# A change to a kernel

A Trainium2 kernel in Tile. Each change is traced through the code before it is run; then its result is given, and at the end why.

## The inputs

From the reference program:

~~~python
D_MODEL = 1024
BATCH = 1
SEQ = 2048
DEPTH = 1
GRID_W = 64
CTX_LEN = 256
HEAD_DIM = 64
ATTN_WIDTH = D_MODEL // 2
N_Q_HEADS = ATTN_WIDTH // HEAD_DIM
N_KV_HEADS = N_Q_HEADS // 4
Q_PER_KV = N_Q_HEADS // N_KV_HEADS
KV_WIDTH = N_KV_HEADS * HEAD_DIM
WINDOW = 128
BLOCK = 128
ROPE_BASE = 10000.0
RWKV_WIDTH = D_MODEL // 2
RWKV_HEAD_DIM = 64
RWKV_HEADS = RWKV_WIDTH // RWKV_HEAD_DIM
DECAY_LORA = 32
ICLR_LORA = 32
GATE_LORA = 96
RWKV_IN_WIDTH = 3 * RWKV_WIDTH + DECAY_LORA + ICLR_LORA + GATE_LORA
SHORT_CONV = 3
N_BRANCHES = 2
IN_WIDTH = ATTN_WIDTH + 2 * KV_WIDTH + RWKV_IN_WIDTH + N_BRANCHES * D_MODEL
D_FF = 4 * D_MODEL
N_MOD = 6
NORM_EPS = 1e-6
LNX_EPS = 1e-5 * RWKV_HEAD_DIM
IN_SPLITS = [ATTN_WIDTH, ATTN_WIDTH + KV_WIDTH, ATTN_WIDTH + 2 * KV_WIDTH,
             ATTN_WIDTH + 2 * KV_WIDTH + RWKV_IN_WIDTH]
kernel_name = "hybrid_gqa_rwkv7_dit_block"
_drawn_inputs = setup_inputs
def setup_inputs(seed: int = 0) -> dict:
    key = jax.random.key(seed)
    ks = iter(jax.random.split(key, 32))
    def nrm(shape, s):
        return jax.random.normal(next(ks), shape, jnp.float32) * s
    D = D_MODEL
    L = DEPTH
    conv_base = jnp.asarray([0.25, 1.0, 0.25], jnp.float32)[None, :, None]
    return {
        "x": nrm((BATCH, SEQ, D), 1.0),
        "c": nrm((BATCH, D), 1.0),
        "ctx": nrm((BATCH, CTX_LEN, D), 1.0),
        "c_ctx": nrm((D,), 1.0),
        "w_ada": nrm((L, D, N_MOD * D), 0.5 * D ** -0.5),
        "b_ada": nrm((L, N_MOD * D), 0.02),
        "norm1_g": 1.0 + nrm((L, D), 0.05),
        "w_in": nrm((L, D, IN_WIDTH), D ** -0.5),
        "sink": nrm((L, N_Q_HEADS), 0.5),
        "conv_w": conv_base + nrm((L, SHORT_CONV, RWKV_IN_WIDTH), 0.05),
        "decay_w0": nrm((L, 2, RWKV_WIDTH), 0.5),
        "decay_w2": nrm((L, 2, DECAY_LORA, RWKV_WIDTH), DECAY_LORA ** -0.5),
        "iclr_a0": nrm((L, 2, RWKV_WIDTH), 0.5),
        "iclr_a2": nrm((L, 2, ICLR_LORA, RWKV_WIDTH), ICLR_LORA ** -0.5),
        "gate_g2": nrm((L, GATE_LORA, RWKV_WIDTH), GATE_LORA ** -0.5),
        "k_k": 1.0 + nrm((L, RWKV_WIDTH), 0.1),
        "k_a": 1.0 + nrm((L, RWKV_WIDTH), 0.1),
        "r_k": nrm((L, RWKV_HEADS, RWKV_HEAD_DIM), 0.1),
        "lnx_w": 1.0 + nrm((L, RWKV_WIDTH), 0.05),
        "lnx_b": nrm((L, RWKV_WIDTH), 0.02),
        "w_branch_attn": nrm((L, ATTN_WIDTH, D), ATTN_WIDTH ** -0.5),
        "w_branch_rwkv": nrm((L, RWKV_WIDTH, D), RWKV_WIDTH ** -0.5),
        "w_out": nrm((L, D, D), D ** -0.5),
        "norm2_g": 1.0 + nrm((L, D), 0.05),
        "w_mlp_up": nrm((L, D, D_FF), D ** -0.5),
        "w_mlp_down": nrm((L, D_FF, D), D_FF ** -0.5),
        "norm_f_g": 1.0 + nrm((D,), 0.05),
    }
def setup_inputs(seed=0):
    import zlib
    import numpy as np
    out = dict(_drawn_inputs(seed))
    spreads = {}
    factors = {'ctx': 5.159,
     'norm1_g': 3.713,
     'sink': 8.0,
     'decay_w0': 3.491,
     'decay_w2': 3.727,
     'k_k': 200.0,
     'k_a': 3.036,
     'lnx_w': 64.0,
     'lnx_b': 200.0,
     'norm2_g': 8.0}
    for name, (base, spread) in spreads.items():
        noise = np.random.default_rng([zlib.crc32(name.encode()), seed]).standard_normal(out[name].shape)
        drawn = base * np.exp(spread * noise) if base else spread * noise
        out[name] = jnp.asarray(drawn.astype(out[name].dtype))
    for name, factor in factors.items():
        out[name] = (out[name] * factor).astype(out[name].dtype)
    return out
~~~

## The kernel

This version passes the check below. Parts that the changes do not touch are left out, as marked.

~~~python
from contextlib import ExitStack
import concourse.bass as bass
import concourse.tile as tile
from concourse import mybir
from concourse._compat import with_exitstack
F32 = mybir.dt.float32
F32R = mybir.dt.float32r
BF16 = mybir.dt.bfloat16
AF = mybir.ActivationFunctionType
ALU = mybir.AluOpType
AX = mybir.AxisListType
PSUM = bass.MemoryType.PSUM
DRAM = bass.MemoryType.DRAM
P = 128
D = 1024
KC = D // P
SEQ = 2048
CTX = 256
T = CTX + SEQ
H = 8
NP = 4
C = 64
NCH = T // C
W = 256
NW = T // W
CW = W // C
# ... lines 27 to 29 left out
O_G1, O_G2, O_B, O_CONV, O_W0, O_A0, O_KK, O_KA, O_RK, O_LW, O_LB, N_PP = (
    0, 8, 16, 64, 64 + 45, 64 + 53, 64 + 61, 64 + 65, 64 + 69, 64 + 73, 64 + 77, 64 + 81)
C_ID, C_MA, C_BLK, C_SEL, C_RST, C_HS, C_LB, C_DL, C_KS, C_ZERO, N_CC = (
    0, 128, 256, 384, 896, 1152, 1154, 1282, 1286, 1288, 1289)
GL8R, GBL = 1280, 256
THIRDS = (((0, 256), (256, 512)), ((768, 384), (1152, 384)), ((1536, 384), (1920, 384)))
@with_exitstack
def tile_hybrid_block(ctx: ExitStack, tc: tile.TileContext, io: dict, out: bass.AP, dbg=None, stop=99):
    nc = tc.nc
    act, dve, pool, pe, sp = nc.scalar, nc.vector, nc.gpsimd, nc.tensor, nc.sync
    dram = ctx.enter_context(tc.tile_pool(name="dram", bufs=1, space=DRAM))
    u_d = dram.tile([14, P, T], F32, name="u_d")
    q_d = dram.tile([NP, P, SEQ], F32, name="q_d")
# ... lines 43 to 49 stand in the diff
    bon_d = dram.tile([NP, P, SEQ], F32, name="bon_d")
    sg_d = dram.tile([96, SEQ], F32, name="sg_d")
    const = ctx.enter_context(tc.tile_pool(name="const", bufs=1))
    pp = const.tile([P, N_PP], F32, name="pp")
    sp.dma_start(out=pp, in_=io["pp"])
    cc = const.tile([P, N_CC], F32, name="cc")
    sp.dma_start(out=cc, in_=io["cc"])
    ident = cc[:, C_ID:C_ID + P]
    expo = const.tile([P, 16], F32, name="expo")
    pool.memset(expo, -0.5)
    p12 = ExitStack()
    keep = p12.enter_context(tc.tile_pool(name="keep", bufs=1))
    pc = keep.tile([P, 2, NP, NCH], F32, name="pc")
    vtok = keep.tile([P, T // P, P], F32, name="vtok")
    mod1 = const.tile([P, 2, KC, 2], F32, name="mod1")
    mod2 = const.tile([P, 4, KC], F32, name="mod2")
    def col(o, n=1):
        return pp[:, o:o + n]
    hw0 = const.tile([P, 8], F32, name="hw0")
    dve.tensor_scalar(out=hw0, in0=col(O_W0, 8), scalar1=0.5, scalar2=None, op0=ALU.mult)
    ha0 = const.tile([P, 8], F32, name="ha0")
    dve.tensor_scalar(out=ha0, in0=col(O_A0, 8), scalar1=0.5, scalar2=None, op0=ALU.mult)
    hkk = const.tile([P, 4], F32, name="hkk")
    dve.tensor_scalar(out=hkk, in0=col(O_KK, 4), scalar1=-0.5, scalar2=None, op0=ALU.mult)
    kab = const.tile([P, 4], F32, name="kab")
    dve.tensor_scalar(out=kab, in0=col(O_KA, 4), scalar1=0.5, scalar2=None, op0=ALU.mult)
    kaa = const.tile([P, 4], F32, name="kaa")
    dve.tensor_scalar(out=kaa, in0=col(O_KA, 4), scalar1=-0.5, scalar2=1.0, op0=ALU.mult, op1=ALU.add)
    def dump(name, ap):
        if dbg and name in dbg:
            sp.dma_start(out=dbg[name], in_=ap)
    sil = const.tile([P, KC, 2], F32, name="sil")
    cin = const.tile([P, KC, 2], F32, name="cin")
    sp.dma_start(out=cin, in_=io["cT"])
    act.activation(sil, cin, AF.Tanh, scale=0.5)
# ... lines 85 to 102 stand in the diff
    dump("mod1", mod1)
    p1 = ExitStack()
    hpool = p1.enter_context(tc.tile_pool(name="hT", bufs=1))
    xpool = p1.enter_context(tc.tile_pool(name="xin", bufs=4))
    wpool = p1.enter_context(tc.tile_pool(name="w1", bufs=2))
    epool = p1.enter_context(tc.tile_pool(name="ev", bufs=2))
    prep = p1.enter_context(tc.tile_pool(name="prep", bufs=1))
    acc = p1.enter_context(tc.tile_pool(name="acc", bufs=3, space=PSUM))
    trp = p1.enter_context(tc.tile_pool(name="trp", bufs=2, space=PSUM))
    prp = p1.enter_context(tc.tile_pool(name="prp", bufs=3, space=PSUM))
    def rstd_of(pl, x, tag, ss=None, sqtag=None, sqbufs=1):
        sq = pl.tile([P, D], BF16, name=f"sq_{tag}", tag=sqtag or f"sq_{tag}", bufs=sqbufs)
        if ss is None:
# ... lines 116 to 120 left out
    def split_w(pl, src, n, tag, hb, lb):
        lo = pl.tile([P, n], F32R, name=f"lo_{tag}", bufs=lb)
        hi = pl.tile([P, n], F32R, name=f"hi_{tag}", bufs=hb)
        return hi, lo
    def norm_block(t0, n, tag):
        hi = hpool.tile([P, KC, n], F32R, name=f"hh_{t0}", tag=f"hh{tag}")
        lo = hpool.tile([P, KC, n], F32R, name=f"hl_{t0}", tag=f"hl{tag}")
        xs = []
        for i in range(n // P):
            t = t0 + i * P
            x = xpool.tile([P, D], F32, name="x")
            src = io["ctx"][t:t + P] if t < CTX else io["x"][t - CTX:t - CTX + P]
# ... lines 133 to 150 left out
    def load_w(kind, c0, m):
        lo = wpool.tile([P, KC, P], F32R, name="w_lo")
        hi = wpool.tile([P, KC, P], F32R, name="w_hi")
        raw = wpool.tile([P, KC, P], F32, name="w_raw", bufs=2)
# ... lines 155 to 172 left out
        sp.dma_start(out=cs[:, :, :n], in_=io["rope"][:, :, l0:l0 + n])
        sw = epool.tile([P, 512], F32, name="sw")
        for qd in range(4):
# ... lines 176 to 183 left out
    def project(blocks, hs, gs):
        for kind, g, c0, m in gs:
            wh, wl = load_w(kind, c0, m)
            for (t0, n), (hh, hl) in zip(blocks, hs):
# ... lines 188 to 193 left out
                if kind == "u":
                    st = epool.tile([P, 512], F32, name="st", bufs=3)
                    act.activation(st[:m, :n], ps[:m, :n], AF.Copy)
                    sp.dma_start(out=u_d[g, :m, t0:t0 + n], in_=st[:m, :n])
                elif kind == "k":
                    st = epool.tile([P, 512], F32, name="st", bufs=3)
                    if isc:
                        act.activation(st[:, :n], ps[:, :n], AF.Copy)
                    else:
                        rope(ps, t0, n, st[:, :n])
                    sp.dma_start(out=k_d[:, t0:t0 + n], in_=st[:, :n])
                elif kind == "v":
                    st = epool.tile([P, 512], F32, name="st", bufs=3)
                    act.activation(st[:, :n], ps[:, :n], AF.Copy)
                    tp = trp.tile([P, 512], F32, name="tr")
                    for i in range(n // P):
                        pe.transpose(tp[:, i * P:(i + 1) * P], st[:, i * P:(i + 1) * P], ident)
                    act.activation(vtok[:, t0 // P:t0 // P + n // P, :].rearrange("p a b -> p (a b)"),
                                   tp[:, :n], AF.Copy)
                elif kind == "q":
                    st = epool.tile([P, 512], F32, name="st", bufs=3)
                    rope(ps, t0, n, st[:, :n])
                    sp.dma_start(out=q_d[g, :, l0:l0 + n], in_=st[:, :n])
                else:
                    st = epool.tile([P, 512], F32, name="st", bufs=3)
                    act.activation(st[:, :n], ps[:, :n], AF.Tanh, scale=0.5)
                    sp.dma_start(out=g_d[g, :, l0:l0 + n], in_=st[:, :n])
    lora = []
    for nm in ("decay_w2", "iclr_a2"):
        wr = hpool.tile([96, 2, 512], F32R, name=f"{nm}_r")
        raw = wpool.tile([P, KC, P], F32, name="lraw", tag="w_raw", bufs=2)
        raw = raw[:96].rearrange("p (d a) n -> p d (a n)", d=2)
        for j in range(3):
            sp.dma_start(out=raw[32 * j:32 * j + 32], in_=io[nm].rearrange("d r n -> r d n"))
        act.activation(wr, raw, AF.Copy)
        dve.tensor_tensor(out=wr[64:96], in0=raw[64:96], in1=wr[64:96].bitcast(F32), op=ALU.subtract)
        lora.append(wr)
    def conv(dst, src, g, m, tmp_tag):
        o = O_CONV + 3 * g
        n = dst.shape[-1]
        act.activation(dst, src[:, 1:1 + n], AF.Copy, scale=pp[:m, o + 1:o + 2])
        dve.scalar_tensor_tensor(out=dst, in0=src[:, 0:n], scalar=pp[:m, o:o + 1], in1=dst, op0=ALU.mult, op1=ALU.add)
        dve.scalar_tensor_tensor(out=dst, in0=src[:, 2:2 + n], scalar=pp[:m, o + 2:o + 3], in1=dst,
                                 op0=ALU.mult, op1=ALU.add)
    def halo(t0):
        lo = t0 == 0 or t0 == CTX
        hi = t0 + W == CTX or t0 + W == T
# ... lines 241 to 251 left out
    def ch(ap):
        return ap.rearrange("p (c t) -> p c t", t=C)
    def prepare(t0):
        isc = t0 < CTX
        l0 = t0 - CTX
        c0 = t0 // C
        ul = prep.tile([96, 3, W + 2], F32, name="ul")
        nl = 2 if isc else 3
        to, fr = span(ul[:, :nl], t0)
# ... lines 261 to 274 left out
        if not isc:
# ... lines 276 to 278 left out
            dve.tensor_scalar(out=sg, in0=sg, scalar1=0.5, scalar2=0.5, op0=ALU.mult, op1=ALU.add)
            sp.dma_start(out=sg_d[:, l0:l0 + W], in_=sg)
        rkv = []
        ssp = prp.tile([P, W // P, H], F32, name="ss_ps", tag="prp")
        for p in range(NP):
            u3 = prep.tile([P, 3, W + 2], F32, name="u3", bufs=2)
            to, fr = span(u3, t0)
            sp.dma_start(out=u3[:, :, to], in_=u_d[p:12:NP, :, fr].rearrange("j p t -> p j t"))
            x3 = prep.tile([P, 3, W], F32, name="x3", bufs=4)
            for j in range(3):
                conv(x3[:, j], u3[:, j], 4 * j + p, P, "x3")
            sq = prep.tile([P, W], F32, name="ksq", bufs=1)
            act.activation(sq, x3[:, 1], AF.Square, scale=col(O_KK + p))
            for i in range(W // P):
# ... lines 293 to 298 stand in the diff
        snp = prp.tile([H, W], F32, name="snt_ps", tag="prp")
        for i in range(W // P):
            pe.transpose(snp[:, i * P:(i + 1) * P], sn[:, i, :], ident)
        snt = prep.tile([H, W], F32, name="snt")
        act.activation(snt, snp, AF.Copy)
        bon = None if isc else prep.tile([P, NP, W], F32, name="bon")
        for cpl in range(NP // 2):
            nkk, kss = [], []
            for p in (2 * cpl, 2 * cpl + 1):
                nb = prp.tile([P, W], F32, name="nb_ps", tag="prp")
                pe.matmul(nb, cc[:H, C_SEL + p * P:C_SEL + (p + 1) * P], snt, start=True, stop=True)
                kk = prep.tile([P, W], F32, name="kk", bufs=3)
                dve.scalar_tensor_tensor(out=kk, in0=rkv[p][:, 1], scalar=hkk[:, p:p + 1], in1=nb, op0=ALU.mult,
                                         op1=ALU.mult)
                nkk.append(kk)
# ... lines 314 to 320 stand in the diff
                    i = d * NP + p
                    r, k, v = rkv[p][:, 0], rkv[p][:, 1], rkv[p][:, 2]
                    kk, ks = nkk[e], kss[e]
                    zz = prp.tile([P, 2, W], F32, name="zz_ps", tag="prp")
                    for j in range(2):
                        pe.matmul(zz[:, j], lora[j][:, d, p * P:(p + 1) * P], xw[j], start=True, stop=True)
                    lam = prep.tile([P, W], F32, name="lam", bufs=2)
                    act.activation(ch(lam), o(ch(zz[:, 0])), AF.Tanh, scale=0.5, bias=hw0[:, i:i + 1])
                    ta = prep.tile([P, W], F32, name="ta", bufs=2)
                    act.activation(ch(ta), o(ch(zz[:, 1])), AF.Tanh, scale=0.5, bias=ha0[:, i:i + 1])
                    pool.tensor_scalar(out=lam, in0=lam, scalar1=C1, scalar2=C1, op0=ALU.mult, op1=ALU.add)
                    cum = prep.tile([P, W], F32, name="cum", bufs=2)
                    dve.tensor_tensor_scan(out=cum, data0=cc[:, C_RST:C_RST + W], data1=lam, initial=0.0,
                                           op0=ALU.mult, op1=ALU.add)
                    ep = prep.tile([P, CW, C + 1], F32, name="ep", bufs=2)
                    pool.memset(ep[:, :, 0:1], 1.0)
                    act.activation(ep[:, :, 1:], ch(cum), AF.Exp)
# ... lines 338 to 347 stand in the diff
                    dve.tensor_scalar(out=ta, in0=ta, scalar1=kab[:, p:p + 1], scalar2=kaa[:, p:p + 1], op0=ALU.mult,
                                      op1=ALU.add)
                    kd = ks if d == 0 else ta
                    dve.tensor_tensor(out=ch(kd), in0=ch(ta), in1=o(ch(k)), op=ALU.mult)
                    dve.tensor_tensor(out=bk[:, :, e, 1], in0=ch(kd), in1=ch(em), op=ALU.mult)
# ... lines 353 to 360 stand in the diff
                for e in range(2):
                    p = 2 * cpl + e
                    ks = kss[e]
                    dve.scalar_tensor_tensor(out=ks, in0=rkv[p][:, 0], scalar=col(O_RK + p), in1=ks, op0=ALU.mult,
                                             op1=ALU.mult)
                    bp = prp.tile([P, W], F32, name="bon_ps", tag="prp")
                    pe.matmul(bp, cc[:, C_BLK:C_BLK + P], ks, start=True, stop=True)
                    dve.tensor_tensor(out=bon[:, p], in0=bp, in1=rkv[p][:, 2], op=ALU.mult)
        if not isc:
            sp.dma_start(out=bon_d[:, :, l0:l0 + W].rearrange("a p t -> p a t"), in_=bon)
    ready = ((0, 1), (2, 3, 4), (8, 7, 6, 5))
    def norms(blocks):
        return [norm_block(t0, n, "a" if i == 0 else "b") for i, (t0, n) in enumerate(blocks)]
    hs = norms(THIRDS[0])
    for i, wins in enumerate(ready):
        project(THIRDS[i], hs, groups[:20])
        old = hs
        if i + 1 < len(THIRDS):
            hs = norms(THIRDS[i + 1])
        for w in wins:
            prepare(w * W)
        if THIRDS[i][0][0] >= CTX + GL8R:
# ... lines 383 to 389 stand in the diff
        return
    p2 = ExitStack()
    rp = p2.enter_context(tc.tile_pool(name="rp", bufs=2))
    ap_ = p2.enter_context(tc.tile_pool(name="attn", bufs=1))
    chp = p2.enter_context(tc.tile_pool(name="chp", bufs=1, space=PSUM))
    gap = p2.enter_context(tc.tile_pool(name="gates", bufs=1))
    gtp = p2.enter_context(tc.tile_pool(name="gtp", bufs=1, space=PSUM))
    grp = p2.enter_context(tc.tile_pool(name="grp", bufs=1, space=PSUM))
    auxp = p2.enter_context(tc.tile_pool(name="auxp", bufs=1, space=PSUM))
    atp = p2.enter_context(tc.tile_pool(name="atp", bufs=2, space=PSUM))
    oup = p2.enter_context(tc.tile_pool(name="oup", bufs=1, space=PSUM))
    WS = 2
    NWIN = NCH // WS
    NU = 2 * WS * NP
# ... lines 404 to 438 stand in the diff
        sp.dma_start(out=tn, in_=io["eye"])
        tmp = rp.tile([P, 144], F32, name="itmp", bufs=1)
        for k in range(31, 0, -1):
# ... lines 442 to 451 stand in the diff
            r = slice(qd * 32, qd * 32 + 32)
            o = qd % 2 * 32
            dve.transpose(out=st[r, :, o:o + 32].rearrange("p u (b e) -> p b e u", e=2),
                          in_=tn[r].rearrange("p b (e u) -> p b e u", e=2))
        t11 = rp.tile([P, NU, 32], F32, name="t11", bufs=1)
        for h in range(2):
            r = slice(h * C, h * C + 32)
            dve.transpose(out=t11[r], in_=st[r, :, 0:32])
        yp = bank(grp, "yp", "gr").rearrange("p (u t) -> p u t", u=NU)
# ... lines 461 to 467 stand in the diff
            act.activation(ys[r], yp[r], AF.Copy)
        zp = bank(grp, "zp", "gr").rearrange("p (u t) -> p u t", u=NU)
        for u in range(NU):
            for h in range(2):
                r = slice(h * C + 32, h * C + C)
                pe.matmul(zp[h * C:h * C + 32, u], ys[r, u], st[r, u, 32:64], start=True, stop=True,
                          tile_position=(h * C + 32, h * C))
        for h in range(2):
# ... lines 476 to 552 stand in the diff
        if i < (NCH - NCC) // 2:
            act.activation(ysb, src, AF.Copy)
        else:
            yo = rp.tile([P, NP, C], F32, name="yo", bufs=1)
            sp.dma_start(out=yo, in_=y_d[lc])
# ... lines 558 to 567 stand in the diff
    sp.dma_start(out=sinkb, in_=io["sink"].partition_broadcast(P))
    dve.tensor_scalar(out=nsink, in0=sinkb, scalar1=-1.0, scalar2=None, op0=ALU.mult)
    amask = ap_.tile([P, 2, P], BF16, name="amask")
    idb4 = ap_.tile([P, NP, P], BF16, name="idb4")
    for a in range(NP):
        dve.tensor_copy(idb4[:, a], ident)
    am = ap_.tile([P, 2, P], F32, name="am", tag="pT", bufs=3)
    sp.dma_start(out=am, in_=io["amask"])
    dve.tensor_copy(amask, am)
    lb = ap_.tile([P, P], F32R, name="lb")
    dve.tensor_copy(lb, cc[:, C_LB:C_LB + P])
    HB = NB // 4
    KN = CTX + (HB + 2) * P
    kA = ap_.tile([P, 2, KN], F32R, name="kA")
    kB = ap_.tile([P, 2, KN], F32R, name="kB")
# ... lines 583 to 587 left out
    def load_k(at, t0, n):
        for g in range(2):
            for o in range(0, n, 512):
                m = min(512, n - o)
                raw = ap_.tile([P, 512], F32, name="kraw", tag="pT", bufs=3)
# ... lines 593 to 605 left out
    def attention(n):
        qB, rr = qBs[n % 2], rrs[n % 2]
        qA = ap_.tile([P, 2, NP, P], F32R, name="qA", bufs=1)
        qraw = ap_.tile([P, 2, NP, P], F32, name="qraw", bufs=1)
# ... lines 610 to 616 left out
        lo = max(n - 1, 0)
        hi = min(n + 2, NB)
# ... lines 619 to 624 left out
        for g in range(2):
            for a in range(NP):
                h = g * NP + a
                sc = [bank(atp, f"sc{i}", "at") for i in range(2)]
                for i, (k0, kn) in enumerate(spans):
                    pe.matmul(sc[i][:, :kn], qA[:, g, a], kA[:, g, k0:k0 + kn], start=True, stop=False,
                              skip_group_check=True)
                    pe.matmul(sc[i][:, :kn], qB[0:C, g, a], kB[0:C, g, k0:k0 + kn], start=False, stop=True,
                              skip_group_check=True)
                if n > 0:
                    pe.matmul(sc[0][:, 0:P], idb4[:, 0], amask[:, 0], start=False, stop=True, skip_group_check=True)
                if n < NB - 1:
                    pe.matmul(sc[0][:, nk - P:nk], idb4[:, 0], amask[:, 1], start=False, stop=True,
                              skip_group_check=True)
# ... lines 639 to 643 left out
                for i, (k0, kn) in enumerate(spans):
                    pr = ap_.tile([P, 384], BF16, name="pr", bufs=2)
# ... lines 646 to 665 left out
        for b in range(nblk):
# ... lines 667 to 669 left out
            for g in range(2):
# ... lines 671 to 677 left out
                t = ap_.tile([P, NP, P], F32, name="pT", bufs=3)
                act.activation(t, sT, AF.Exp, scale=-1.0)
                pT.append(t)
            for g in range(2):
                pe.matmul(op[hh[g]], vtok[:, vb, hh[g]], pT[g], start=(b == 0), stop=(b == nblk - 1))
        bc = bank(atp, "bc", "at")
        pe.matmul(bc, lb[0:32 + H], rr[0:32 + H], start=True, stop=True)
        bs = ap_.tile([P, NP, P], F32, name="bs", tag="atmp", bufs=1)
        act.activation(bs, bc, AF.Copy)
# ... lines 687 to 705 stand in the diff
        return hi, lo
    def load_h(t0):
        hi = gap.tile([P, KC, GBL], F32R, name="gh")
        lo = gap.tile([P, KC, GBL], F32R, name="gl")
        for k in range(0, KC, 2):
            raw = gap.tile([P, 2, GBL], F32, name="graw", bufs=2)
            sp.dma_start(out=raw, in_=h_d[:, k:k + 2, t0:t0 + GBL])
            act.activation(hi[:, k:k + 2], raw, AF.Copy)
            pool.tensor_tensor(out=lo[:, k:k + 2], in0=raw, in1=hi[:, k:k + 2].bitcast(F32), op=ALU.subtract)
        return hi, lo
    def gate(t0, g, hi, lo):
        wh, wl = load_gw(groups[20 + g][2])
        ps = bank(gtp, "gt", "gt")
        gemm(ps, wh, wl, hi, lo, P, GBL)
        ob = gap.tile([P, GBL], F32, name="gob", bufs=2)
# ... lines 721 to 745 stand in the diff
                gate(t0, g, *hs)
    p2.close()
    p12.close()
    dump("y", y_d); dump("ya", ya_d)
    if stop <= 2:
        return
    x1_d = dram.tile([SEQ, D], F32, name="x1_d")
    TB = 512
    dve.scalar_tensor_tensor(out=mod2[:, 2], in0=mod2[:, 2], scalar=1.0, in1=col(O_G2, KC), op0=ALU.add, op1=ALU.mult)
    late = ctx.enter_context(tc.tile_pool(name="late", bufs=1))
    gbc = late.tile([P, 2, D], F32, name="gbc")
    p3 = ExitStack()
    mw = p3.enter_context(tc.tile_pool(name="mw", bufs=1))
    mp = p3.enter_context(tc.tile_pool(name="mp", bufs=2))
    mps = p3.enter_context(tc.tile_pool(name="mps", bufs=4, space=PSUM))
# ... lines 761 to 775 left out
    for k in range(KC):
        raw = mp.tile([P, D], F32, name="x1t", bufs=1)
        sp.dma_start(out=raw, in_=w_out[:, k])
# ... lines 779 to 781 left out
    sp.dma_start(out=g2, in_=io["gate_g2"])
# ... lines 783 to 786 left out
    def load_branch(b, j):
        lo = mp.tile([P, NP, P], F32R, name=f"br_lo{b}", bufs=2)
        hi = mp.tile([P, NP, P], F32R, name=f"br_hi{b}", bufs=2)
        raw = mp.tile([P, NP, P], F32, name="br_raw", tag="btile")
# ... lines 791 to 800 left out
    def rwkv_out(tb):
        t0 = tb * TB
# ... lines 803 to 824 left out
        sp.dma_start(out=sgt, in_=sg_d[:, t0:t0 + TB])
        yh = mp.tile([P, NP, TB], F32R, name="yr_h", bufs=1)
        yl = mp.tile([P, NP, TB], F32R, name="yr_l", bufs=1)
        for p in range(NP):
# ... lines 829 to 833 left out
            bt = mp.tile([P, TB], F32, name="btile")
# ... lines 835 to 841 left out
    for tb in range(SEQ // TB):
        t0 = tb * TB
# ... lines 844 to 847 left out
        sp.dma_start(out=yar, in_=ya_d[:, :, t0:t0 + TB].rearrange("a p t -> p a t"))
# ... lines 849 to 876 left out
                tt = mp.tile([P, 512], F32, name="wt")
# ... lines 878 to 885 left out
    hp = p4.enter_context(tc.tile_pool(name="h2", bufs=1))
    fw = p4.enter_context(tc.tile_pool(name="fw", bufs=2))
# ... lines 888 to 892 left out
    sp.dma_start(out=gfb, in_=io["gf"].partition_broadcast(P))
# ... lines 894 to 898 left out
    def load_f(src, tag, shape, bufs):
        lo = fw.tile(shape, F32R, name=f"{tag}_lo", bufs=bufs)
        hi = fw.tile(shape, F32R, name=f"{tag}_hi", bufs=bufs)
        raw = fw.tile(shape, F32, name=f"{tag}_raw", tag="f_raw")
        sp.dma_start(out=raw, in_=src)
# ... lines 904 to 906 left out
    for hf in range(SEQ // HT):
        b0 = hf * HT
        h2 = []
        for b in range(HT // TB):
            hh = hp.tile([P, KC, TB], F32R, name=f"h2h{b}")
# ... lines 912 to 930 left out
        for fg in range(NF // FG):
# ... lines 932 to 934 left out
            for b in range(HT // TB):
                hh, hl = h2[b]
# ... lines 937 to 974 left out
def layout(inputs):
    import numpy as np
    I = {k: np.asarray(v) for k, v in inputs.items()}
# ... lines 978 to 980 left out
    io = {}
# ... lines 982 to 986 left out
        io[n] = I[n][0]
# ... lines 988 to 1002 left out
    cc = np.zeros((P, N_CC), f)
# ... lines 1004 to 1022 left out
    io["cc"] = cc
    nf = 16
    inv = np.power(f(10000.0), -np.arange(nf, dtype=f) / f(nf))
    row = np.repeat(np.arange(SEQ // 64, dtype=f), 64)
    colp = np.tile(np.arange(64, dtype=f), SEQ // 64)
    ang = np.concatenate([row[:, None] * inv, colp[:, None] * inv], axis=-1).astype(f)
    cos, sin = np.cos(ang).T, np.sin(ang).T
    am = np.zeros((P, 2, P), f)
    i = np.arange(P)[:, None]
    j = np.arange(P)[None]
    am[:, 0] = np.where(j >= i, 0.0, 1e30)
    am[:, 1] = np.where(j <= i, 0.0, 1e30)
    io["amask"] = am
    eye = np.zeros((4, 2, 16, 16, 32), f)
    for e in range(2):
        for b in range(16):
            eye[:, e, :, b, 2 * b + e] = 1.0
    io["eye"] = eye.reshape(P, 16, 32)
    io["rope"] = np.stack([np.concatenate([cos] * 4), np.concatenate([-sin, sin] * 2)], axis=1).astype(f)
    return {k: np.ascontiguousarray(v) for k, v in io.items()}
def kernel(**inputs):
    import concourse.bacc as _bacc
    import concourse.tile as _tile
    from concourse.bass_utils import run_bass_kernel_spmd as _run
    arrays = {f"in_{k}": v for k, v in layout(inputs).items()}
    nc = _bacc.Bacc("TRN2", target_bir_lowering=False, num_devices=1)
    io = {k[3:]: nc.dram_tensor(k, v.shape, mybir.dt.from_np(v.dtype), kind="ExternalInput").ap()
          for k, v in arrays.items()}
    out = nc.dram_tensor("out_0_dram", _OUT, F32, kind="ExternalOutput").ap()
    with _tile.TileContext(nc) as tc:
        tile_hybrid_block(tc, io, out)
    r = _run(nc, [arrays], core_ids=[0])
    return r.results[0]["out_0_dram"]
~~~

## The check

Each version is built for the chip and then run in the instruction-level simulator with its race detector on. The run must end, and the outputs must be finite and agree with the reference within bounds. A version can fail by a data race, a semaphore race, a deadlock, NaN or inf, wrong values, a read of memory that it has not written, or a refusal by the build. The simulator fills memory that was never written with NaN and refuses most reads of bytes that still belong to an earlier tile. Tile gives a tile its slot at its first write; tiles of one tag take their slots in the order in which the code first writes them, while other ready work may be reordered; a deadlock over slots is found when the kernel is built.

## Change 1, to the kernel above

~~~diff
--- before.py
+++ after.py
@@ -43,7 +43,9 @@
     k_d = dram.tile([P, T], F32, name="k_d")
     g_d = dram.tile([16, P, SEQ], F32, name="g_d")
     h_d = dram.tile([P, KC, GL8R], F32, name="h_d")
-    kr_d = dram.tile([2, NCH, P, NP, 3 * C], F32, name="kr_d")
+    ka_d = dram.tile([2, NCH, P, NP, C], F32, name="ka_d")
+    rho_d = dram.tile([2, NCH, P, NP, C], F32, name="rho_d")
+    v_d = dram.tile([T, 2, NP, C], F32, name="v_d")
     bk_d = dram.tile([2, NCH, P, NP, 2 * C], F32, name="bk_d")
     y_d = dram.tile([SEQ // C, P, NP, C], F32, name="y_d")
     ya_d = dram.tile([NP, P, SEQ], F32, name="ya_d")
@@ -85,18 +87,29 @@
     dve.scalar_tensor_tensor(out=sil, in0=sil, scalar=1.0, in1=cin, op0=ALU.add, op1=ALU.mult)
     dve.tensor_scalar(out=sil, in0=sil, scalar1=0.5, scalar2=None, op0=ALU.mult)
     w_ada = io["w_ada"].rearrange("(k p) n -> p k n", p=P)
-    with tc.tile_pool(name="ada", bufs=2) as adap, tc.tile_pool(name="adaps", bufs=1, space=PSUM) as adaps:
-        ps = adaps.tile([P, 2, KC, 2], F32, name="mod_ps")
+    silr = const.tile([P, KC, 16, 2], F32, name="silr")
+    dve.tensor_copy(silr, sil.unsqueeze(2).broadcast_to([P, KC, 16, 2]))
+    def ada_rows(ps, k, wt, n):
+        for q in range(4):
+            pe.matmul(ps[32 * q:32 * q + 32, :n], silr[:, k], wt[:, q * n:(q + 1) * n], start=True, stop=True,
+                      tile_position=(0, 32 * q))
+    with tc.tile_pool(name="ada", bufs=4) as adap, tc.tile_pool(name="adaps", bufs=2, space=PSUM) as adaps:
+        rows = adap.tile([P, 512], F32, name="ada_rows", bufs=1)
+        for k in range(KC):
+            wt = adap.tile([P, 2 * D], F32, name="ada_w")
+            sp.dma_start(out=wt, in_=w_ada[:, k, 0:2 * D])
+            ps = adaps.tile([P, 512], F32, name="mod_ps")
+            ada_rows(ps, k, wt, 512)
+            if k == 0:
+                dve.tensor_copy(rows, ps)
+            else:
+                dve.tensor_tensor(out=rows, in0=ps, in1=rows, op=ALU.add)
+        ps = adaps.tile([P, 4, P], F32, name="mod_ps")
         for j in range(4):
-            wt = adap.tile([P, KC, 512], F32, name="ada_w")
-            sp.dma_start(out=wt, in_=w_ada[:, :, j * 512:(j + 1) * 512])
-            for m in range(4):
-                f = j * 4 + m
-                for k in range(KC):
-                    pe.matmul(ps[:, f // KC, f % KC, :], wt[:, k, m * P:(m + 1) * P], sil[:, k, :],
-                              start=(k == 0), stop=(k == KC - 1))
-        dve.tensor_tensor(out=mod1, in0=ps, in1=col(O_B, 16).rearrange("p (m k) -> p m k", m=2).unsqueeze(3)
-                          .broadcast_to([P, 2, KC, 2]), op=ALU.add)
+            pe.transpose(ps[:, j], rows[:, j * P:(j + 1) * P], ident)
+        for q in range(4):
+            dve.tensor_tensor(out=mod1[:, q // 2, q % 2 * 4:q % 2 * 4 + 4], in0=ps[:, :, 32 * q:32 * q + 2],
+                              in1=col(O_B + 4 * q, 4).unsqueeze(2).broadcast_to([P, 4, 2]), op=ALU.add)
         dve.scalar_tensor_tensor(out=mod1[:, 1], in0=mod1[:, 1], scalar=1.0,
                                  in1=col(O_G1, KC).unsqueeze(2).broadcast_to([P, KC, 2]),
                                  op0=ALU.add, op1=ALU.mult)
@@ -293,6 +306,13 @@
                 pe.matmul(ssp[:, i, 2 * p:2 * p + 2], sq[:, i * P:(i + 1) * P], cc[:, C_HS:C_HS + 2],
                           start=True, stop=True)
             rkv.append(x3)
+        for i in range(W // P):
+            vp = prp.tile([P, NP, 2, C], F32, name="vt_ps", tag="prp")
+            for p in range(NP):
+                pe.transpose(vp[:, p].rearrange("t h c -> t (h c)"), rkv[p][:, 2, i * P:(i + 1) * P], ident)
+            vt = prep.tile([P, 2, NP, C], F32, name="vt")
+            act.activation(vt.rearrange("t h a c -> t a h c"), vp, AF.Copy)
+            sp.dma_start(out=v_d[t0 + i * P:t0 + (i + 1) * P], in_=vt)
         sn = prep.tile([P, W // P, H], F32, name="sn")
         dve.tensor_scalar(out=sn, in0=ssp, scalar1=1e-24, scalar2=None, op0=ALU.max)
         pool.tensor_tensor(out=sn, in0=sn, in1=expo.rearrange("p (a b) -> p a b", b=H), op=ALU.pow)
@@ -314,7 +334,8 @@
                 kss.append(prep.tile([P, W], F32, name="ks", bufs=3))
             for d in range(2):
                 o = (lambda a: a) if d == 0 else rv
-                kr = prep.tile([P, CW, 2, 3, C], F32, name="kr", bufs=2)
+                ka = prep.tile([P, CW, 2, C], F32, name="ka", bufs=2)
+                rho = prep.tile([P, CW, 2, C], F32, name="rho", bufs=2)
                 bk = prep.tile([P, CW, 2, 2, C], F32, name="bk", bufs=2)
                 for e in range(2):
                     p = 2 * cpl + e
@@ -338,10 +359,9 @@
                     pool.tensor_copy(pc[:, d, p, c0:c0 + CW], ep[:, :, C])
                     em = cum
                     act.activation(em, cum, AF.Exp, scale=-1.0)
-                    dve.scalar_tensor_tensor(out=kr[:, :, e, 0], in0=o(ch(kk)), scalar=-2.0, in1=ep[:, :, 0:C],
+                    dve.scalar_tensor_tensor(out=ka[:, :, e], in0=o(ch(kk)), scalar=-2.0, in1=ep[:, :, 0:C],
                                              op0=ALU.mult, op1=ALU.mult)
-                    dve.tensor_tensor(out=kr[:, :, e, 1], in0=o(ch(r)), in1=ep[:, :, 1:], op=ALU.mult)
-                    act.activation(kr[:, :, e, 2], o(ch(v)), AF.Copy)
+                    dve.tensor_tensor(out=rho[:, :, e], in0=o(ch(r)), in1=ep[:, :, 1:], op=ALU.mult)
                     dve.scalar_tensor_tensor(out=bk[:, :, e, 0], in0=ch(ta), scalar=1.0, in1=o(ch(kk)), op0=ALU.add,
                                              op1=ALU.mult)
                     dve.tensor_tensor(out=bk[:, :, e, 0], in0=bk[:, :, e, 0], in1=ch(em), op=ALU.mult)
@@ -353,8 +373,8 @@
                     if d == 1 and not isc:
                         pool.tensor_tensor(out=ch(ks), in0=ch(ks), in1=o(ch(ta)), op=ALU.add)
                 pr = slice(2 * cpl, 2 * cpl + 2)
-                sp.dma_start(out=kr_d[d, c0:c0 + CW, :, pr, :].rearrange("c p e t -> p c e t"),
-                             in_=kr.rearrange("p c e a t -> p c e (a t)"))
+                for dst, src in ((ka_d, ka), (rho_d, rho)):
+                    sp.dma_start(out=dst[d, c0:c0 + CW, :, pr, :].rearrange("c p e t -> p c e t"), in_=src)
                 sp.dma_start(out=bk_d[d, c0:c0 + CW, :, pr, :].rearrange("c p e t -> p c e t"),
                              in_=bk.rearrange("p c e a t -> p c e (a t)"))
             if not isc:
@@ -383,7 +403,7 @@
             project(THIRDS[i], old, groups[20:])
     p1.close()
     dump("u", u_d[:12]); dump("q", q_d); dump("g", g_d); dump("kT", k_d); dump("vtok", vtok)
-    dump("kr", kr_d); dump("bk", bk_d); dump("bon", bon_d)
+    dump("kap", ka_d); dump("rho", rho_d); dump("vv", v_d); dump("bk", bk_d); dump("bon", bon_d)
     dump("pc", pc); dump("sg", sg_d)
     if stop <= 1:
         p12.close()
@@ -404,35 +424,30 @@
     NCC = CTX // C
     order = [list(range(NCH)), list(range(NCC - 1, -1, -1)) + list(range(NCH - 1, NCC - 1, -1))]
     hh = (slice(0, C), slice(C, P))
-    mk = cc[:, C_MA:C_MA + P].unsqueeze(1).broadcast_to([P, NP, P])
-    gl = rp.tile([P, 2, 3 * NU, P], F32, name="gl", bufs=1)
+    strict = cc[:, C_MA:C_MA + C].unsqueeze(1).broadcast_to([P, NP, C])
+    incl = cc[:, C_MA + C:C_MA + P].unsqueeze(1).broadcast_to([P, NP, C])
     def place(step, d):
-        return (step % (3 * WS) * 2 + d) * NP, (step % WS * 2 + d) * NP
+        return (step % WS * 2 + d) * NP
     def bank(pl, name, tag):
         return pl.tile([P, 512], F32, name=name, tag=tag)
-    def gram(step, d):
+    def gram(ga, step, d):
         c = order[d][step]
-        u0, _ = place(step, d)
-        kr = rp.tile([P, NP, P], F32, name="krg", bufs=1)
-        sp.dma_start(out=kr, in_=kr_d[d, c, :, :, :P])
-        bk = rp.tile([P, NP, P], F32, name="bkg", bufs=1)
+        u0 = place(step, d)
+        ka = rp.tile([P, NP, C], F32, name="kg")
+        sp.dma_start(out=ka, in_=ka_d[d, c])
+        bk = rp.tile([P, NP, P], F32, name="bkg")
         sp.dma_start(out=bk, in_=bk_d[d, c])
-        for h in range(2):
-            g = bank(grp, "g", "gr").rearrange("p (a b) -> p a b", a=NP)
-            for p in range(NP):
-                if h == 0:
-                    pe.matmul(g[:, p], bk[0:C, p], kr[0:C, p], start=True, stop=True)
-                else:
-                    for a in range(2):
-                        pe.matmul(g[hh[1 - a], p], bk[C:P, p, a * C:a * C + C], kr[C:P, p], start=True, stop=True)
-            dve.tensor_tensor(out=gl[:, h, u0:u0 + NP], in0=g, in1=mk, op=ALU.mult)
-    def inverse(w):
-        g0 = w % 3 * NU
+        g = bank(grp, "g", "gr").rearrange("p (a b) -> p a b", b=C)
+        for p in range(NP):
+            for r in hh:
+                pe.matmul(g[r, p], bk[r, p, 0:C], ka[r, p], start=True, stop=True)
+        dve.tensor_tensor(out=ga[:, u0:u0 + NP], in0=g[:, 0:NP], in1=strict, op=ALU.mult)
+    def inverse(gl):
         au = rp.tile([P, 32, 32], F32, name="au", bufs=1)
         for qd in range(4):
             r = slice(qd * 32, qd * 32 + 32)
             o = qd % 2 * 32
-            src = gl[r, qd // 2, g0:g0 + NU, o:o + 32].rearrange("p u t -> p t u")
+            src = gl[r, :, o:o + 32].rearrange("p u t -> p t u")
             dve.transpose(out=au[r].rearrange("p t (e u) -> p t e u", e=2),
                           in_=src.unsqueeze(2).broadcast_to([32, 32, 2, NU]))
         tn = rp.tile([P, 16, 32], F32, name="tn", bufs=1)
@@ -442,10 +457,10 @@
             b = k // 2
             m = 16 - b
             t = tmp[:, :m * k].rearrange("p (a b) -> p a b", b=k)
-            dve.tensor_tensor(out=t, in0=tn[:, b:, k:k + 1].broadcast_to([P, m, k]),
+            pool.tensor_tensor(out=t, in0=tn[:, b:, k:k + 1].broadcast_to([P, m, k]),
                                in1=au[:, k:k + 1, 0:k].broadcast_to([P, m, k]), op=ALU.mult)
-            dve.tensor_tensor(out=tn[:, b:, 0:k], in0=tn[:, b:, 0:k], in1=t, op=ALU.add)
-        st = rp.tile([P, NU, C], F32, name="st", bufs=3)
+            pool.tensor_tensor(out=tn[:, b:, 0:k], in0=tn[:, b:, 0:k], in1=t, op=ALU.add)
+        st = rp.tile([P, NU, C], F32, name="st", bufs=4)
         for h in range(2):
             pool.memset(st[h * C + 32:h * C + C, :, 0:32], 0.0)
         for qd in range(4):
@@ -461,7 +476,7 @@
         ys = rp.tile([P, NU, 32], F32, name="ys", bufs=1)
         for u in range(NU):
             for h in range(2):
-                pe.matmul(yp[h * C + 32:h * C + C, u], gl[h * C:h * C + 32, h, g0 + u, 32:64],
+                pe.matmul(yp[h * C + 32:h * C + C, u], gl[h * C:h * C + 32, u, 32:64],
                           t11[h * C:h * C + 32, u], start=True, stop=True, tile_position=(h * C, h * C + 32))
         for h in range(2):
             r = slice(h * C + 32, h * C + C)
@@ -476,77 +491,80 @@
             r = slice(h * C, h * C + 32)
             act.activation(st[r, :, 32:64], zp[r], AF.Copy)
         return st
-    xs = []
-    for d in range(2):
-        x = rp.tile([P, NP, C], F32, name=f"x{d}", bufs=2)
-        pool.memset(x, 0.0)
-        xs.append(x)
-    def before(step, d):
-        c = order[d][step]
-        u0, _ = place(step, d)
-        kr = rp.tile([P, NP, 3 * C], F32, name="krs", bufs=2)
-        sp.dma_start(out=kr, in_=kr_d[d, c])
-        bk = rp.tile([P, NP, 2, C], F32, name="bks", bufs=1)
+    class Step:
+        pass
+    def open_step(step, d):
+        s = Step()
+        s.step, s.d, s.c, s.u = step, d, order[d][step], place(step, d)
+        s.w = rp.tile([P, 2, 2, NP, C], F32, name="w", bufs=3)
+        return s
+    def before(s):
+        d, c = s.d, s.c
+        s.ka = rp.tile([P, 2, NP, C], F32, name="ka", bufs=3)
+        s.rho = rp.tile([P, NP, C], F32, name="rho", bufs=3)
+        bk = rp.tile([P, NP, 2, C], F32, name="bks")
         src = bk_d[d, c].rearrange("p a (b t) -> p a b t", b=2)
+        vs = v_d[c * C:(c + 1) * C]
+        if d:
+            vs = vs[::-1]
+        for h, r in enumerate(hh):
+            sp.dma_start(out=s.ka[r, h], in_=ka_d[d, c, r])
+        sp.dma_start(out=s.rho, in_=rho_d[d, c])
         sp.dma_start(out=bk[0:C], in_=src[0:C])
         for a in range(2):
             sp.dma_start(out=bk[C:P, :, 1 - a], in_=src[C:P, :, a])
+        for h in range(2):
+            sp.dma_start(out=s.w[hh[1 - h], :, h].rearrange("t u a c -> t u (a c)"),
+                         in_=vs[:, h].rearrange("t a c -> t (a c)").unsqueeze(1).broadcast_to([C, 2, NP * C]))
         bh = rp.tile([P, NP, P], F32, name="bh", bufs=1)
         pool.tensor_tensor(out=bh, in0=bk.rearrange("p a b t -> p a (b t)"),
                            in1=pc[:, d, :, c:c + 1].broadcast_to([P, NP, P]), op=ALU.mult)
         tb = bank(auxp, "tb", "aux").rearrange("p (a b) -> p a b", a=NP)
         for p in range(NP):
             pe.transpose(tb[:, p], bh[:, p], ident)
-        bt = rp.tile([P, NP, P], F32, name="bt")
-        act.activation(bt, tb, AF.Copy)
-        tv = bank(auxp, "tv", "aux").rearrange("p (a b) -> p a b", a=NP)
-        for p in range(NP):
-            pe.transpose(tv[0:C, p], kr[:, p, 2 * C:], ident)
-        uv = rp.tile([P, 2, NP, C], F32, name="uv")
-        act.activation(uv[C:P, 0], tv[0:C, :, 0:C], AF.Copy)
-        act.activation(uv[0:C, 1], tv[0:C, :, C:P], AF.Copy)
-        avp = bank(auxp, "av", "aux").rearrange("p (a b) -> p a b", b=C)
-        for p in range(NP):
-            pe.matmul(avp[0:C, p], gl[C:P, 0, u0 + p, 0:C], uv[C:P, 0, p], start=True, stop=True)
-            pe.matmul(avp[C:P, p], gl[0:C, 1, u0 + p, 0:C], uv[0:C, 1, p], start=True, stop=True)
-        av = rp.tile([P, NP, C], F32, name="avs")
-        act.activation(av, avp[:, :NP], AF.Copy)
-        return kr, bt, uv, av
-    def chain(st, step, d, pre):
-        c = order[d][step]
-        u0, i0 = place(step, d)
-        kr, bt, uv, av = pre
-        x = xs[d]
+        s.bt = rp.tile([P, NP, P], F32, name="bt", bufs=3)
+        act.activation(s.bt, tb, AF.Copy)
+        s.bm = rp.tile([P, 2, NP, C], F32, name="bm", bufs=3)
+        for h, r in enumerate(hh):
+            g = bank(auxp, "gb", "aux").rearrange("p (b a t) -> p b a t", b=2, a=NP)
+            q = hh[1 - h]
+            for p in range(NP):
+                pe.matmul(g[:, 0, p], bk[r, p].rearrange("p b t -> p (b t)"), s.rho[r, p], start=True, stop=True)
+                pe.matmul(g[q, 1, p], bk[r, p, 1 - h], s.ka[r, h, p], start=True, stop=True)
+            dve.tensor_tensor(out=s.bm[:, h], in0=g[:, 0], in1=incl, op=ALU.mult)
+            dve.tensor_tensor(out=s.ka[q, h], in0=g[q, 1], in1=strict[q], op=ALU.mult)
+    def chain(st, s, nxt):
+        d, c, w = s.d, s.c, s.w
         xp = rp.tile([P, NP, C], F32, name="xp")
-        pool.tensor_tensor(out=xp, in0=x, in1=pc[:, d, :, c:c + 1].broadcast_to([P, NP, C]), op=ALU.mult)
+        for h, r in enumerate(hh):
+            pool.tensor_tensor(out=xp[r], in0=w[r, 1, h], in1=pc[r, d, :, c:c + 1].broadcast_to([C, NP, C]), op=ALU.mult)
         cp = chp.tile([P, 2, NP, C], F32, name=f"ch{d}")
         for p in range(NP):
-            for r in hh:
-                pe.matmul(cp[r, 0, p], kr[r, p, 0:C], x[r, p], start=True, stop=True)
+            for h, r in enumerate(hh):
+                pe.matmul(cp[r, 0, p], s.ka[:, h, p], w[:, 1, h, p], start=True, stop=True)
         g = rp.tile([P, NP, C], F32, name="g")
-        dve.tensor_tensor(out=g, in0=cp[:, 0], in1=av, op=ALU.add)
+        dve.tensor_copy(g, cp[:, 0])
         for p in range(NP):
             for r in hh:
-                pe.matmul(cp[r, 0, p], st[r, i0 + p], g[r, p], start=True, stop=True)
-        act.activation(uv[0:C, 0], cp[0:C, 0], AF.Copy)
-        dve.tensor_copy(uv[C:P, 1], cp[C:P, 0])
-        for p in range(NP):
+                pe.matmul(cp[r, 0, p], st[r, s.u + p], g[r, p], start=True, stop=True)
+        act.activation(w[0:C, 0, 0], cp[0:C, 0], AF.Copy)
+        dve.tensor_copy(w[C:P, 0, 1], cp[C:P, 0])
+        if nxt is not None:
+            for p in range(NP):
+                for h, r in enumerate(hh):
+                    pe.matmul(cp[r, 0, p], s.bt[:, p, r], w[:, 0, h, p], start=True, stop=True)
             for h, r in enumerate(hh):
-                pe.matmul(cp[r, 0, p], bt[:, p, r], uv[:, h, p], start=True, stop=True)
-        xn = rp.tile([P, NP, C], F32, name=f"x{d}", bufs=2)
-        dve.tensor_tensor(out=xn, in0=xp, in1=cp[:, 0], op=ALU.add)
-        xs[d] = xn
-        if step < NCC:
+                dve.tensor_tensor(out=nxt.w[r, 1, h], in0=xp[r], in1=cp[r, 0], op=ALU.add)
+        if s.step < NCC:
             return
         yp = cp[:, 1]
         for p in range(NP):
             for h, r in enumerate(hh):
-                pe.matmul(yp[r, p], uv[:, h, p], gl[:, h, u0 + p, C:P], start=(p == 0), stop=False,
-                          skip_group_check=True)
+                pe.matmul(yp[r, p], w[:, 0, h, p], s.bm[:, h, p], start=(p == 0), stop=False, skip_group_check=True)
         for p in range(NP):
             for h, r in enumerate(hh):
-                pe.matmul(yp[r, p], x[r, p], kr[r, p, C:P], start=False, stop=True, skip_group_check=True)
-        i = step - NCC
+                pe.matmul(yp[r, p], w[r, 1, h, p], s.rho[r, p], start=False, stop=True, skip_group_check=True)
+        i = s.step - NCC
         lc = c - NCC
         src = yp if d == 0 else yp[:, :, ::-1]
         ysb = rp.tile([P, NP, C], F32, name="ysb")
@@ -558,10 +576,11 @@
             dve.tensor_tensor(out=ysb, in0=src, in1=yo, op=ALU.add)
         sp.dma_start(out=y_d[lc], in_=ysb)
     def window(w):
+        ga = rp.tile([P, NU, C], F32, name="ga")
         for j in range(WS):
             for d in range(2):
-                gram(w * WS + j, d)
-        return inverse(w)
+                gram(ga, w * WS + j, d)
+        return inverse(ga)
     NB = SEQ // P
     nsink = ap_.tile([P, H], F32, name="nsink")
     sinkb = ap_.tile([P, H], F32, name="sinkb")
@@ -687,19 +706,29 @@
         ob = ap_.tile([P, NP, P], F32, name="ob", bufs=1)
         dve.tensor_tensor(out=ob, in0=op, in1=bs, op=ALU.mult)
         sp.dma_start(out=ya_d[:, :, n * P:(n + 1) * P].rearrange("a p t -> p a t"), in_=ob)
-    def ada2(f):
-        wt = ap_.tile([P, KC, P], F32, name="ada_w2", tag="qraw", bufs=1)
-        c0 = 2 * D + f * P
-        sp.dma_start(out=wt, in_=w_ada[:, :, c0:c0 + P])
-        ps = bank(atp, "adp", "at")
+    def ada2(m):
+        rows = ap_.tile([P, 256], F32, name="ada_rows")
         for k in range(KC):
-            pe.matmul(ps[:, 0:1], wt[:, k], sil[:, k, 0:1], start=(k == 0), stop=(k == KC - 1))
-        dve.tensor_tensor(out=mod2[:, f // KC, f % KC:f % KC + 1], in0=ps[:, 0:1],
-                          in1=pp[:, O_B + 16 + f:O_B + 17 + f], op=ALU.add)
+            wt = ap_.tile([P, D], F32, name="ada_w2", tag="qraw", bufs=1)
+            sp.dma_start(out=wt, in_=w_ada[:, k, (2 + m) * D:(3 + m) * D])
+            ps = bank(atp, "adp", "at")
+            ada_rows(ps, k, wt, 256)
+            if k == 0:
+                dve.tensor_copy(rows, ps[:, :256])
+            else:
+                dve.tensor_tensor(out=rows, in0=ps[:, :256], in1=rows, op=ALU.add)
+            yield
+        ps = bank(atp, "adt", "at")
+        for j in range(2):
+            pe.transpose(ps[:, j * P:(j + 1) * P], rows[:, j * P:(j + 1) * P], ident)
+        for j in range(2):
+            dve.tensor_tensor(out=mod2[:, m, j:KC:2], in0=ps[:, j * P:(j + 1) * P:32],
+                              in1=pp[:, O_B + 16 + m * KC + j:O_B + 16 + (m + 1) * KC:2], op=ALU.add)
+        yield
     def load_gw(c0):
-        lo = gap.tile([P, KC, P], F32R, name="gw_lo", bufs=1)
-        hi = gap.tile([P, KC, P], F32R, name="gw_hi", bufs=1)
-        raw = gap.tile([P, KC, P], F32, name="gw_raw")
+        lo = gap.tile([P, KC, P], F32R, name="gw_lo", bufs=2)
+        hi = gap.tile([P, KC, P], F32R, name="gw_hi", bufs=2)
+        raw = gap.tile([P, KC, P], F32, name="gw_raw", bufs=2)
         sp.dma_start(out=raw, in_=w_in[:, :, c0:c0 + P])
         act.activation(hi, raw, AF.Copy)
         pool.tensor_tensor(out=lo, in0=raw, in1=hi.bitcast(F32), op=ALU.subtract)
@@ -721,25 +750,33 @@
         act.activation(ob, ps[:, :GBL], AF.Tanh, scale=0.5)
         sp.dma_start(out=g_d[g, :, t0:t0 + GBL], in_=ob)
     gate_work = [(t0, g) for t0 in range(0, GL8R, GBL) for g in range(16)]
-    sts = [window(w) for w in range(2)]
-    pre = [before(0, d) for d in range(2)]
+    AHEAD = 3
+    sts = [window(w) for w in range(AHEAD)]
+    cur = [open_step(0, d) for d in range(2)]
+    for d in range(2):
+        for h, r in enumerate(hh):
+            pool.memset(cur[d].w[r, 1, h], 0.0)
+        before(cur[d])
     load_k(0, 0, CTX)
     hs = None
+    mods = (x for m in range(4) for x in ada2(m))
     for w in range(NWIN):
         for step in range(w * WS, w * WS + WS):
             for d in range(2):
-                chain(sts[w], step, d, pre[d])
-                if step + 1 < NCH:
-                    pre[d] = before(step + 1, d)
-        if w + 2 < NWIN:
-            sts.append(window(w + 2))
+                nxt = open_step(step + 1, d) if step + 1 < NCH else None
+                chain(sts[w], cur[d], nxt)
+                cur[d] = nxt
+                if nxt is not None:
+                    before(nxt)
+        if w + AHEAD < NWIN:
+            sts.append(window(w + AHEAD))
         if w < NB:
             if w % HB == 0:
                 b0, b1 = key_span(w)
                 load_k(CTX, CTX + b0 * P, (b1 - b0) * P)
             attention(w)
-            for f in range(2 * w, 2 * w + 2):
-                ada2(f)
+            for _ in range(3):
+                next(mods, None)
             for t0, g in gate_work[5 * w:5 * w + 5]:
                 if g == 0:
                     hs = load_h(t0)
~~~

### Trace

1. Hunks in order.
   - DRAM: `kr_d` becomes `ka_d`, `rho_d` and `v_d`.
   - Modulation: `silr`, `ada_rows` with `tile_position=(0, 32 * q)`, tag `mod_ps` at 2 bufs, tag `ada_w` at 4.
   - `prepare`: `vp` on tag `prp`, `vt` to `v_d`; `kr` split into `ka` and `rho`.
   - Scan: `place` returns one index; `gram` fills `ga`; `inverse` reads `gl[r, :, ...]`; the inner loop moves to `pool`; `st` gets 4 bufs.
   - `Step`, `open_step`, `before`, `chain`: `w`, `ka`, `rho`, `bt`, `bm` at 3 bufs; av and state products merged to K=128.
   - `ada2` becomes a generator; `gw_*` get 2 bufs; `AHEAD = 3`.

2. First modulation. `silr[:, k]` is [128, 16, 2], 32 stationary columns; the output is 32 partitions by 512 fp32, one bank. The four q differ in column tile and quadrant, so each `start=True` clears only its own quadrant, by the Trainium skill's zero-region rule. Row 32q+s holds features q*512..q*512+511 for condition s. The transpose gives `ps[p, j, 32q+s]`, chunk f = 4q+j. The write goes to `mod1[:, q // 2, q % 2 * 4 + j]`, that is f//8 and f%8, with bias 4q+j. For q=3, j=3, f=15 lands at [1, 7]. The summation happens in SBUF `rows`, first written at k=0. Does a 3-D stationary pattern pass? Its 32 elements are contiguous, one element step along the partition, and no printed line refuses it; the builder's own check is not shown.

3. `ada2`. Row 32q, column n is feature q*256+n, chunk 2q+j after transpose j. `ps[:, j*P:(j+1)*P:32]` has four entries, q=0..3, going to `mod2[:, m, j:KC:2]`, chunks j, j+2, j+4, j+6. Row 32q uses `sil` column 0, matching the removed `sil[:, k, 0:1]`. Does the generator finish? Four m give 4*9 = 36 yields; 16 windows with 3 calls give 48. It ends at w=11, before `mod2` is read. `ada_w2` is 4096 B, the same as `qraw` on that tag, and its last read is a matmul with no later dependency on the next `qraw`.

4. `prepare`. `vp` is 4*2*64*4 = 2048 B, one bank. `prp` has three slots: `ssp` takes one, the two `vp` the others, and `snp` is the fourth. Can `snp` starve? `ssp` is released by the `sn` maximum, which waits for `ssp` matmuls and for no later work, so a slot comes free. `vt` is [token, h, pair, c], and its DMA matches `v_d` rows t0+i*128. `ka` and `rho` are [P, 4, 2, 64], matching "p c e t". Space: `kr` gave 12288 B; `ka`+`rho` 8192, `vt` 2048, `silr` 1024 in total 11264, less than before.

5. `gram` and `inverse`. `bk[r, p, 0:C]` is the b half raw from `bk_d`; output partitions r hold head h, as old `gl[0:C, 0]` and `gl[C:P, 1]` did. `place` gives 0, 4, 8, 12 over two steps and two directions, filling all 16 of `ga`. The two row tiles write different quadrants (0-63 and 64-127), so the same-quadrant collision does not arise. Pool operands `tn`, `au`, `tmp` are all SBUF, and every Q7 core reads only its own partitions.

6. `before`, orientation. `bk` rows 0:C are (b, k); rows C:P are swapped to (k, b). For h=0, `bk[r, p, 1]` is k; for h=1, `bk[r, p, 0]` is k. Thus `g[q, 1, p]` holds sum k·kappa with source tokens on partitions q, masked by `strict[q]` into `s.ka[q, h]`. `w[q, 1, h]` holds v at those partitions, because the DMA writes `hh[1 - h]`. The K=128 product in `chain` therefore sums kappa·x and A·v, the old `cp + av`. Every byte of `s.ka` has a writer: DMA at r, DVE at q.

7. `bm`. `g[:, 0, p]` has rows (b, k) for h=0 and (k, b) for h=1; `w[:, 0, h]` has (u, v) and (v, u). They match, and so does `bt`, transposed from the same order. Within one bank all matmuls use the one row tile r; the next `gb` needs the `aux` slot, released by both DVE reads.

8. v order. Old `v` passed `o(...)`; now `vs[::-1]` reverses 64 rows for d=1, equal to a within-chunk reversal. (The body of `rv` is left out; its use as `o(ch(...))` and the final `yp[:, :, ::-1]` agree with that.) The source is [64, 2, 256] with a zero step in the middle, and a source may repeat. The destination names each element once.

9. First trip: `w` slots. Step (0,0) takes slot 0, (0,1) slot 1, and `nxt` (1,0) slot 2, first written by the add in `chain`. (1,1) needs slot 0, last read in `chain` (0,0), which waits for nothing later. A middle trip, (5,0), reuses the slot of (3,1), whose chain is already in the code. Last: at step 35 `nxt` is None, the state update is skipped and `xp` is unread. `w[r, 1, h]` at step 0 comes from the memsets, so no half of `w[:, 1]` is unwritten. `w[:, 0]` gets u from ACT and DVE, v from the DMA.

10. `cp` bank. State matmuls start before `yp`. Could reordering let one clear `yp`'s bits? Bits are per quadrant, and `cp[:, 0]` and `cp[:, 1]` are one tile in one bank, where Tile keeps TensorE instructions in queue order; the state matmul comes earlier in code. `yp` starts at p=0 per half, p=1..3 overwrite clear bits, then the rho products add.

11. `st` lookahead: three windows first, the fourth after window 0's chain, and window(4) reuses slot 0 after window 0. w=14 appends window 17, the last. Space in `rp`: `gl` returns 49152 B and `kr`, `uv`, `av`, `x` more; the additions there total less, and `gw_*` add 12 KiB. The sum shrinks by about 5 KiB. The later phase gains only `silr`, 1 KiB; its total is not formable.

12. Weighing. No fault follows from the printed lines. The riskiest new access is the K=128 read of `w[:, 1, h, p]`, whose two halves come from different writers; the `nxt.w[r, 1, h]` add plus the DMA to `s.w[hh[1 - h], :, h]` close it. Residual doubt lies in builder acceptance of the 3-D stationary operand and the reversed DRAM source. The forecast is a pass.

Verdict before the run: it passes the check (chance of passing: 82 in 100).

### Result

The version was refused by the build.

~~~text
ValueError: I-9569: neuron-cc cannot compile the DMA traced at kernel.py:517. Its source access pattern on v_d_64 is [[-512, 64], [0, 2], [1, 256]] ([step, count] in elements, after Bass reshaped it to match the other side), starting at element 130560. Dim 0 has a step of -512, and only a later dim may step backwards through DRAM. Issue one DMA for each step of dim 0, or copy in forward order and reorder afterwards (a matmul with a flipped identity reverses the partitions of finite values).
  line 1091, in kernel: r = _run(nc, [arrays], core_ids=[0])
~~~

## Trying a fix

The message refuses the source of the v load in `before`: `[-512, 64]` in dim 0. One row of `v_d` holds 2*4*64 = 512 elements, and `vs = vs[::-1]` reverses its 64 rows for d=1. The start 130560 is 255*512: `order[1][0]` is chunk 3, whose last row is 255. The forward load of d=0, same shape, was traced before it. The change's `vs[::-1]` set this off. The old code reversed tokens on the free axis, in `o(ch(v))`. A repair can supply rows already reversed inside each chunk. `prepare` can do so: ACT reverses the free axis before the transpose, and `v_d` gets one plane per direction. That avoids 64 DMAs per half and needs no flipped matrix. No other printed DMA reverses dim 0.

~~~diff
--- before.py
+++ after.py
@@ -46,5 +46,5 @@
     ka_d = dram.tile([2, NCH, P, NP, C], F32, name="ka_d")
     rho_d = dram.tile([2, NCH, P, NP, C], F32, name="rho_d")
-    v_d = dram.tile([T, 2, NP, C], F32, name="v_d")
+    v_d = dram.tile([2, T, 2, NP, C], F32, name="v_d")
     bk_d = dram.tile([2, NCH, P, NP, 2 * C], F32, name="bk_d")
     y_d = dram.tile([SEQ // C, P, NP, C], F32, name="y_d")
@@ -307,11 +307,17 @@
                           start=True, stop=True)
             rkv.append(x3)
-        for i in range(W // P):
-            vp = prp.tile([P, NP, 2, C], F32, name="vt_ps", tag="prp")
-            for p in range(NP):
-                pe.transpose(vp[:, p].rearrange("t h c -> t (h c)"), rkv[p][:, 2, i * P:(i + 1) * P], ident)
-            vt = prep.tile([P, 2, NP, C], F32, name="vt")
-            act.activation(vt.rearrange("t h a c -> t a h c"), vp, AF.Copy)
-            sp.dma_start(out=v_d[t0 + i * P:t0 + (i + 1) * P], in_=vt)
+        for d in range(2):
+            for i in range(W // P):
+                vp = prp.tile([P, NP, 2, C], F32, name="vt_ps", tag="prp")
+                for p in range(NP):
+                    vi = rkv[p][:, 2, i * P:(i + 1) * P]
+                    if d:
+                        vr = prep.tile([P, P], F32, name="vr", tag="ksq", bufs=1)
+                        act.activation(ch(vr), ch(vi)[:, :, ::-1], AF.Copy)
+                        vi = vr
+                    pe.transpose(vp[:, p].rearrange("t h c -> t (h c)"), vi, ident)
+                vt = prep.tile([P, 2, NP, C], F32, name="vt")
+                act.activation(vt.rearrange("t h a c -> t a h c"), vp, AF.Copy)
+                sp.dma_start(out=v_d[d, t0 + i * P:t0 + (i + 1) * P], in_=vt)
         sn = prep.tile([P, W // P, H], F32, name="sn")
         dve.tensor_scalar(out=sn, in0=ssp, scalar1=1e-24, scalar2=None, op0=ALU.max)
@@ -505,7 +511,5 @@
         bk = rp.tile([P, NP, 2, C], F32, name="bks")
         src = bk_d[d, c].rearrange("p a (b t) -> p a b t", b=2)
-        vs = v_d[c * C:(c + 1) * C]
-        if d:
-            vs = vs[::-1]
+        vs = v_d[d, c * C:(c + 1) * C]
         for h, r in enumerate(hh):
             sp.dma_start(out=s.ka[r, h], in_=ka_d[d, c, r])
~~~

Every v load now steps +512, the form already traced for d=0. Each 128-token piece holds two whole chunks, so reversing `t` in `ch` gives the old order of d=1. `vr` takes 512 B in the 1024 B slot of `ksq`, so SBUF does not grow; `v_d` doubles in DRAM. The single `ksq` slot only serialises copy and transpose. The main risk is a later fault in checks never reached by the first build. Chance of passing: 77 in 100.

The patched version passed the check.

The run confirms the cause and the patch: forward reads of the second `v_d` plane are accepted and the outputs agree with the reference; the patched version was not run on a chip. The patch cures the fault. The body of `rv` is left out, so that the reversal through `ch` gives the old order of d=1 is read from the uses of `rv` and borne out by the outputs, not by its printed lines. The v loads in `before` stay direct DMAs. It gives up the single copy of `v_d`, adds copies, transposes and stores in `prepare`, and serialises the reversed copies through the one `ksq` slot.

## Why change 1 failed

The deciding rule comes from the message: only a later dim may step backwards through DRAM. Here dim 0 walks the 64 destination partitions, so the token reversal fell on the one dim where it is refused.

On a chip. The build refuses this version, so no program exists and nothing reaches a chip.

The trace in hindsight. Step 8 went wrong. It quoted `vs[::-1]`, confirmed the token order, wrote "The source is [64, 2, 256] with a zero step in the middle", and left out the sign of the first dim's step. It checked that a source may repeat, but assumed without checking that the build accepts a negative step on dim 0 of a DRAM source. Step 12 listed "the reversed DRAM source" as residual doubt and still forecast a pass.

The printed code shows the novelty: the stored `v` used to come from `act.activation(kr[:, :, e, 2], o(ch(v)), AF.Copy)`, and `yp[:, :, ::-1]` is likewise an engine read. Writing the source out as step and count pairs would have exposed the negative first step.

The doubt in step 2 over the 3-D stationary `silr[:, k]` is settled by the run: the patched version leaves that operand as it was and passed. Of the counts, the 36 yields and the last appended window 17 recount correctly.

To carry over. When a DMA is to read DRAM backwards, for instance because a change moves a reversal out of an engine operand, write the DRAM source as step and count pairs: this build refuses a negative step on dim 0, though by the message a later dim may have one. A reversal on dim 0 can be stored reversed, reordered on chip, or moved by one DMA for each step of dim 0, as the message offers.
